# A change to a kernel

A Trainium2 kernel in Tile. Each change is traced through the code before it is run; then its result is given, and at the end why.

## The inputs

From the reference program:

~~~python
D_MODEL = 1024
BATCH = 1
SEQ = 512
DEPTH = 1
GRID_W = 64
CTX_LEN = 256
NA_HEADS = 8
NA_HEAD_DIM = 64
NA_WIN_ROWS = 8
NA_WIN_COLS = 16
GDN_HEADS = 4
GDN_HEAD_DIM = 128
GDN_CONV = 5
GDN_CHUNK = 64
D_FF = 2816
N_MOD = 9
ROPE_THETA = 10000.0
LN_EPS = 1e-6
NORM_EPS = 1e-6
DEEPNORM_ALPHA = (2 * DEPTH) ** 0.25
DEEPNORM_BETA = (8 * DEPTH) ** -0.25
NA_W = NA_HEADS * NA_HEAD_DIM
GDN_W = GDN_HEADS * GDN_HEAD_DIM
IN_SIZES = (NA_W, NA_W, NA_W, 3 * GDN_W, GDN_W, 2 * GDN_HEADS, 2 * GDN_HEADS, D_MODEL, D_MODEL)
kernel_name = 'hybrid_natten_gdn_macaron_dit_layer'
_drawn_inputs = setup_inputs
def setup_inputs(seed: int = 0) -> dict:
    key = jax.random.key(seed)
    ks = jax.random.split(key, 22)
    f32 = jnp.float32
    def nrm(k, shape, scale=1.0):
        return jax.random.normal(k, shape, f32) * scale
    n_in = sum(IN_SIZES)
    dt = jnp.exp(jax.random.uniform(ks[14], (DEPTH, 2, GDN_HEADS), f32, math.log(1e-3), math.log(1e-1)))
    return {
        'x': nrm(ks[0], (BATCH, SEQ, D_MODEL)),
        'c': nrm(ks[1], (BATCH, D_MODEL)),
        'ctx': nrm(ks[2], (BATCH, CTX_LEN, D_MODEL)),
        'c_ctx': nrm(ks[3], (D_MODEL,)),
        'w_ada': nrm(ks[4], (DEPTH, D_MODEL, N_MOD * D_MODEL), 0.5 * D_MODEL ** -0.5),
        'b_ada': nrm(ks[5], (DEPTH, N_MOD * D_MODEL), 0.02),
        'ln_g': 1.0 + nrm(ks[6], (DEPTH, 3, D_MODEL), 0.02),
        'ln_b': nrm(ks[7], (DEPTH, 3, D_MODEL), 0.02),
        'ffn1_w_in': nrm(ks[8], (DEPTH, D_MODEL, 2 * D_FF), D_MODEL ** -0.5),
        'ffn1_w_out': nrm(ks[9], (DEPTH, D_FF, D_MODEL), DEEPNORM_BETA * D_FF ** -0.5),
        'w_in': nrm(ks[10], (DEPTH, D_MODEL, n_in), D_MODEL ** -0.5),
        'na_rpb': nrm(ks[11], (DEPTH, NA_HEADS, 2 * NA_WIN_ROWS - 1, 2 * NA_WIN_COLS - 1), 0.1),
        'gdn_conv_w': nrm(ks[12], (DEPTH, GDN_CONV, 3 * GDN_W), GDN_CONV ** -0.5),
        'gdn_a_log': jnp.log(jax.random.uniform(ks[13], (DEPTH, 2, GDN_HEADS), f32, 1.0, 16.0)),
        'gdn_dt_bias': dt + jnp.log(-jnp.expm1(-dt)),
        'gdn_norm_w': 1.0 + nrm(ks[15], (DEPTH, GDN_HEAD_DIM), 0.02),
        'w_pa': nrm(ks[16], (DEPTH, NA_W, D_MODEL), NA_W ** -0.5),
        'w_pb': nrm(ks[17], (DEPTH, GDN_W, D_MODEL), GDN_W ** -0.5),
        'w_o': nrm(ks[18], (DEPTH, D_MODEL, D_MODEL), DEEPNORM_BETA * D_MODEL ** -0.5),
        'ffn2_w_in': nrm(ks[19], (DEPTH, D_MODEL, 2 * D_FF), D_MODEL ** -0.5),
        'ffn2_w_out': nrm(ks[20], (DEPTH, D_FF, D_MODEL), DEEPNORM_BETA * D_FF ** -0.5),
    }
def setup_inputs(seed=0):
    import zlib
    import numpy as np
    out = dict(_drawn_inputs(seed))
    spreads = {}
    factors = {'ctx': 5.743,
     'c_ctx': 3.452,
     'b_ada': 7.221,
     'na_rpb': 8.0,
     'gdn_a_log': 5.941,
     'gdn_dt_bias': 3.325,
     'gdn_norm_w': 8.0}
    for name, (base, spread) in spreads.items():
        noise = np.random.default_rng([zlib.crc32(name.encode()), seed]).standard_normal(out[name].shape)
        drawn = base * np.exp(spread * noise) if base else spread * noise
        out[name] = __import__('jax').numpy.asarray(drawn.astype(out[name].dtype))
    for name, factor in factors.items():
        out[name] = (out[name] * factor).astype(out[name].dtype)
    return out
~~~

## The kernel

This version passes the check below. Parts that the changes do not touch are left out, as marked.

~~~python
from contextlib import nullcontext
import math
from contextlib import ExitStack
import numpy as np
import concourse.bass as bass
import concourse.tile as tile
from concourse import mybir
F32 = mybir.dt.float32
F32R = mybir.dt.float32r
AF = mybir.ActivationFunctionType
ALU = mybir.AluOpType
AX = mybir.AxisListType.X
PSUM = bass.MemoryType.PSUM
DRAM = bass.MemoryType.DRAM
P = 128
D = 1024
KT = D // P
NX = 512
NCT = 256
NF = 22
HF = NF // 2
EPS = 1e-6
ALPHA = 2.0 ** 0.25
NEG = -1.0e30
NA_C0 = (0, 8, 24, 32)
FWD_CH = (0, 1, 2, 3, 4, 5)
BWD_CH = (1, 0, 5, 4, 3, 2)
MSTR = P * P + P
C_MF = 0
C_MB = 128
C_U = 256
C_L = 384
C_SL = 512
C_SF = 640
C_N = 768
SEC = {"qa": 0, "ka": 512, "va": 1024, "q": 1536, "k": 2048, "v": 2560, "z": 3072, "ab": 3584, "ga": 3600, "gb": 4624}
def _win_index():
    tiles, idx = [], {}
    for name, n in (("k", 4), ("v", 4), ("q", 4), ("va", 4), ("ka", 4), ("qa", 4), ("z", 4), ("ga", 8), ("gb", 8)):
        for m in range(n):
            idx[(name, m)] = len(tiles)
            tiles.append(SEC[name] + m * P)
    return tiles, idx
WIN_COLS, WIN_IDX = _win_index()
def body(ctx, tc, I, out, dbg=None):
    nc = tc.nc
    V, S, G, T = nc.vector, nc.scalar, nc.gpsimd, nc.tensor
    dbg = dbg or {}
    def pool(name, side="left", space=None):
        kw = dict(name=name, bufs=1, reuse_waits="tile")
        if space is not None:
            kw["space"] = space
        else:
            kw["side"] = side
        g = tc.tile_pool(**kw)
        st = ExitStack()
        p = st.enter_context(g)
        return p, st.close
    uid = [0]
    def tl(p, shape, tag, bufs=1, dt=F32):
        uid[0] += 1
        return p.tile(list(shape), dt, name=f"{tag}_{uid[0]}", tag=tag, bufs=bufs)
    def tt(e, o, a, b, op):
        e.tensor_tensor(o, a, b, op)
# ... lines 65 to 68 left out
    ident_t = tl(cp, [P, P], "ident")
    ident = ident_t[:]
    one_row = tl(cp, [1, P], "one_row")
    G.memset(one_row[:], 1.0)
# ... lines 73 to 76 left out
    bcol = tl(cp, [P, 72], "bcol")
    colx = tl(cp, [P, 72], "colx")
    colc = tl(cp, [P, 72], "colc")
    marks = {}
    def rsqrt_eps(sp, src, n, scale=None, eng=G):
        ve = tl(sp, [P, n], f"ve{n}", 4)
        if scale is None:
            marks["ve"] = eng.tensor_scalar(ve[:], src, EPS, None, op0=ALU.add).ins
        else:
            G.tensor_scalar(ve[:], src, scale, EPS, op0=ALU.mult, op1=ALU.add)
        rs = tl(sp, [P, n], f"rs{n}", 4)
        G.tensor_tensor(rs[:], ve[:], mhalf[:, 0:n], ALU.pow)
        return rs
    def ln_stats(sp, src):
        st = tl(sp, [P, 2, 6], "bst", 4)
        V.bn_stats(st[:, 0, :], src[:, 0:512])
        V.bn_stats(st[:, 1, :], src[:, 512:1024])
        mv = tl(sp, [P, 2], "bmv", 4)
        V.bn_aggr(mv[:], st[:])
        return mv, rsqrt_eps(sp, mv[:, 1:2], 1, eng=V)
    def ln_norm(sp, dst, src, act=False, eng=V):
        mv, rs = ln_stats(sp, src)
        if act:
            nb = tl(sp, [P, 1], "nb", 4)
            marks["nb"] = V.tensor_scalar(nb[:], mv[:, 0:1], rs[:, 0:1], -1.0, op0=ALU.mult, op1=ALU.mult).ins
            marks["y"] = S.activation(dst, src[:], AF.Identity, bias=nb[:, 0:1], scale=rs[:, 0:1]).ins
        else:
            eng.tensor_scalar(dst, src[:], mv[:, 0:1], rs[:, 0:1], op0=ALU.subtract, op1=ALU.mult)
    def split(src, hi, lo, behind=()):
        with tc.issue_after(behind[0]) if behind and behind[0] else nullcontext():
            S.copy(hi, src)
        with tc.issue_after(behind[1]) if behind else nullcontext():
            V.tensor_tensor(lo, src, hi.bitcast(F32), ALU.subtract)
    def to_u(tp, pp, xn, uh, ul, c0, scale, shift, tag="u32", behind=()):
        u32 = tl(tp, [P, KT, P], tag)
        for hb in range(2):
            ps = tl(pp, [P, 4, P], "ps", 8)
            for q in range(4):
                k = hb * 4 + q
                T.transpose(ps[:, q, :], xn[:, k * P:(k + 1) * P], ident)
            for q in range(4):
                k = hb * 4 + q
                S.activation(u32[:, k, :], ps[:, q, :], AF.Identity, bias=shift[:, k:k + 1], scale=scale[:, k:k + 1])
            ks = slice(hb * 4, hb * 4 + 4)
            split(u32[:, ks], uh[:, ks, c0:c0 + P], ul[:, ks, c0:c0 + P], behind)
        return u32
    class Stream:
        def __init__(self, wp, srcs, bufs, ahead):
            self.wp, self.srcs, self.bufs, self.ahead = wp, list(srcs), bufs, ahead
            self.q, self.i, self.extra, self.raw, self.behind = [], 0, {}, None, {}
        def fill(self, n):
            while len(self.q) < n and self.i < len(self.srcs):
                src, p, bufs, rp, rb = self.srcs[self.i], self.wp, self.bufs, self.wp, self.bufs
                if isinstance(src, tuple):
# ... lines 131 to 134 left out
                c = src.shape[-1]
                raw = self.raw() if self.raw else tl(rp, [P, D], "wr", rb)
                nc.sync.dma_start(raw[:, 0:c], src)
                hi = tl(p, [P, D], "wh", bufs, F32R)
                lo = tl(p, [P, D], "wl", bufs, F32R)
                split(raw[:, 0:c], hi[:, 0:c], lo[:, 0:c], self.behind.get(self.i, ()))
                self.q.append((hi, lo))
                self.i += 1
        def get(self, ahead=None):
            self.fill((self.ahead if ahead is None else ahead) + 1)
            return self.q.pop(0)
    def mm3(ps, wh, wl, uh, ul, nk=KT):
        for k in range(nk):
            mm3k(ps, wh, wl, uh, ul, k, nk)
    def mm3k(ps, wh, wl, uh, ul, k, nk=KT):
        a, b = wh[:, k * P:k * P + P], wl[:, k * P:k * P + P]
        T.matmul(ps, a, uh[:, k, :], start=(k == 0), stop=False)
        T.matmul(ps, a, ul[:, k, :], start=False, stop=False)
        marks["mm"] = T.matmul(ps, b, uh[:, k, :], start=False, stop=(k == nk - 1)).ins
    def down(pp, ws, hs, ntt, kl, pre=(), between=None, after=None, pieces=0, post=(), n=None):
        banks = [[tl(pp, [P, 512], "ps", 8) for _ in range(2)] for _ in range(ntt)]
        done = [0] * ntt
        def one(i, t, wh, wl, cols=((0, 0, 512), (1, 0, 512)), first=None, last=None):
            hh, hl = hs[i]
            if first is None:
                first, last = done[t] == 0, done[t] == nk - 1
                done[t] += 1
            sl = slice(t * P, (t + 1) * P)
            for j, (a, b) in enumerate(((hh, wh), (hh, wl), (hl, wh))):
                for d, c0, c1 in cols:
                    T.matmul(banks[t][d][:, c0:c1], a[:, sl], b[:, d * 512 + c0:d * 512 + c1], start=first and j == 0, stop=last and j == 2)
        nk = n or len(hs)
        n = nk - len(pre) - len(post)
        for j, (i, w) in enumerate(list(pre) + [(i, None) for i in range(n - kl)]):
            w = w or ws.get()
            for t in range(ntt):
                one(i, t, *w)
            if between:
                between(j)
        tail = list(post)
        if kl:
            ws.fill(kl)
            tail = [(i, ws.get(0)) for i in range(n - kl, n)] + tail
        if tail:
            for t in range(ntt):
                if pieces and t == ntt - 1:
                    n = 1024 // pieces
                    for c in range(0, 1024, n):
                        for j, (i, w) in enumerate(tail):
                            one(i, t, *w, ((c // 512, c % 512, c % 512 + n),), False, j == len(tail) - 1)
                    continue
                for j, (i, w) in enumerate(tail):
                    one(i, t, *w)
                    if after:
                        after(t, j, banks[t])
        return banks, tail
    def to_row(sp, pp, cols, row):
        ps = tl(pp, [8, P], "ps", 8)
        T.transpose(ps[:], cols, ident)
        t = tl(sp, [P, D], "adap")[0:8, 0:P]
        S.activation(t, ps[:], AF.Copy, scale=0.5)
        nc.sync.dma_start(row, t)
    def bcast_row(dst, row):
        nc.sync.dma_start(dst[:], row.rearrange("k p -> (k p)")[None].broadcast_to([P, D]))
    def load_ln(p, i):
        g = tl(p, [P, D], "lng")
        b = tl(p, [P, D], "lnb")
        nc.sync.dma_start(g[:], I["ln_g"][i:i + 1, :].broadcast_to([P, D]))
        nc.sync.dma_start(b[:], I["ln_b"][i:i + 1, :].broadcast_to([P, D]))
        return g, b
    def post_ln(sp, t, g, b):
        mv, rs = ln_stats(sp, t)
        V.scalar_tensor_tensor(t[:], t[:], mv[:, 0:1], g[:], op0=ALU.subtract, op1=ALU.mult)
        marks["x2"] = V.scalar_tensor_tensor(t[:], t[:], rs[:, 0:1], b[:], op0=ALU.mult, op1=ALU.add).ins
    def ffn_unit(tp, pp, A, B, uh, ul, n, hh, hl):
        pa = tl(pp, [P, n], "ps", 8)
        pb = tl(pp, [P, n], "ps", 8)
        mm3(pa[:], A[0], A[1], uh, ul)
        mm3(pb[:], B[0], B[1], uh, ul)
        glu(tp, pa, pb, n, hh, hl)
    gated_by = [None]
    def glu(tp, pa, pb, n, hh, hl):
        s = tl(tp, [P, NX], "fs", 2)
        S.activation(s[:, 0:n], pa[:], AF.Silu)
        gated_by[0] = V.tensor_tensor(s[:, 0:n], s[:, 0:n], pb[:], ALU.mult).ins
        split(s[:, 0:n], hh[:, 0:n], hl[:, 0:n])
    def dot_cols(tp, raw, crow, col, c):
        pr = tl(tp, [P, D], "adap")
        V.scalar_tensor_tensor(pr[:], raw[:], 1.0, crow, op0=ALU.mult, op1=ALU.mult, accum_out=col[:, c:c + 1])
    def spread_crow(pp, r, w):
        ps = [tl(pp, [P, 512], "ps", PSB[0]) for _ in range(2)]
        for d in range(2):
            T.matmul(ps[d][:], one_row[:], r[0:1, w, d * 512:(d + 1) * 512], start=True, stop=True)
        for d in range(2):
            S.activation(r[:, w, d * 512:(d + 1) * 512], ps[d][:], AF.Silu)
    def ada_gen(tps, raw_of, crow):
        for sec in range(2, 9):
            which = [(0, colx)] + ([(1, colc)] if sec < 5 else [])
            sl = slice(sec * 8, sec * 8 + 8)
            for k in range(KT):
                raw = raw_of[0]()
                nc.sync.dma_start(raw[:], I["w_adaT"][sec * KT + k])
                for w, col in which:
                    dot_cols(tps[0], raw, crow[:, w], col, sec * 8 + k)
                if k < KT - 1:
                    yield
            for w, col in which:
                V.scalar_tensor_tensor(col[:, sl], col[:, sl], float(sec % 3 == 1), bcol[:, sl], op0=ALU.add, op1=ALU.add)
                if (w, sec) in gates:
                    rows_due.append((w, sec))
            yield
    def secs(col, s):
        return col[:, s * 8:s * 8 + 8]
    wp, close_wp = pool("w")
    WB = 2
    wx, close_wx = pool("w1x")
    cr, close_cr = pool("cr1")
    crow = tl(cr, [P, 2, D], "crow")
    N1 = 8
    N2 = NF - N1
    CX = 384
    L0, L1, K0, K1 = slice(0, CX), slice(CX, 2 * CX), slice(0, 4), slice(4, 8)
    up, close_up = pool("u1")
    tl(up, [P, 16], "gap")
    uh = tl(up, [P, KT, 2 * CX], "uh", 1, F32R)
    ul = tl(up, [P, KT, 2 * CX], "ul", 1, F32R)
    tl(up, [P, 48], "gap2")
    row_tile = lambda dt: tl(up, [P, 2, CX], "ur", 14, dt)
    ur = dict((k, row_tile(F32)) for j in range(4) for k in (j, j + 4))
    uxh, uxl = uh[:, :, 0:NX], ul[:, :, 0:NX]
    uch, ucl = uh[:, :, NX:], ul[:, :, NX:]
    tp, close_tp = pool("t1")
    hxp, close_hxp = pool("hx1", "right")
    st0, close_st0 = pool("st0", "right")
    raws = [0]
    def raw1():
        raws[0] += 1
        k = raws[0] % 5
        return tl(tp, [P, D], "wr") if k == 0 else tl(tp, [P, D], "ra", 2) if k > 2 else tl(wp, [P, D], "wr", WB)
    def rows(w, ks):
        return [w[k * P:(k + 1) * P, :] for k in ks]
    def tok_src(kind, t):
        return I["x" if kind == "x" else "ctx"][t * P:(t + 1) * P, :]
    xn = {"x": [], "c": []}
    def modulate_k(pp, kind, k):
        w, col, c0, n = (0, colx, 0, NX) if kind == "x" else (1, colc, NX, NCT)
        for sec in range(2):
            raw = raw1()
            nc.sync.dma_start(raw[:], I["w_adaT"][sec * KT + k])
            dot_cols(tp, raw, crow[:, w], col, sec * 8 + k)
        for sec in range(2):
            s = sec * 8 + k
            V.scalar_tensor_tensor(col[:, s:s + 1], col[:, s:s + 1], float(sec), bcol[:, s:s + 1], op0=ALU.add, op1=ALU.add)
        ps = tl(pp, [P, n], "ps", PSB[0])
        for t, x_t in enumerate(xn[kind]):
            T.transpose(ps[:, t * P:(t + 1) * P], x_t[:, k * P:(k + 1) * P], ident)
        u32 = ur[k][:].rearrange("p a n -> p (a n)")[:, c0:c0 + n]
        S.activation(u32, ps[:], AF.Identity, bias=col[:, k:k + 1], scale=col[:, 8 + k:9 + k])
        split(u32, uh[:, k, c0:c0 + n], ul[:, k, c0:c0 + n])
    def order1():
        t = lambda fs: [I["up1"][2 * f + j] for f in fs for j in range(2)]
        dn = lambda a, b: rows(I["dn1"], range(a, b))
        o = t(range(F0, N1)) + t(range(N1)) + dn(0, N1) + dn(0, N1 - 2)
        return [(w, "x") if j % 3 == 1 else w for j, w in enumerate(o)]
    def h_x():
        h = tl(hxp, [P, 2, NX], "hx", N1, F32R)
        return h[:, 0], h[:, 1]
    def h_c():
        h = tl(hcp, [P, 2, NCT], "hc", N1, F32R)
        return h[:, 0], h[:, 1]
    F0, KC, KL1, KL2 = 3, 2, 6, 6
    ADA2 = (2, 2, 2, 2, 3, 3, 3, 4, 4, 4, 4, 4, 5, 0)
    PSB = [2]
    pp0, close_pp0 = pool("pp0", space=PSUM)
    nc.scalar.dma_start(crow[0:1], I["c_row"])
    for t in range(4):
        x_t = tl(st0, [P, D], f"x{t}")[:]
        (nc.scalar if t % 2 else nc.sync).dma_start(x_t, tok_src("x", t))
        xn["x"].append(x_t)
    nc.scalar.dma_start(ident, I["ident"])
    spread_crow(pp0, crow, 0)
    for x_t in xn["x"]:
        ln_norm(tp, x_t, x_t, act=True)
    nc.sync.dma_start(bcol[:], I["b_col"])
    w0, acc0 = [], []
    raw0 = [tl(tp, [P, 3, 512], "s")[:].rearrange("p a n -> p (a n)")[:, 0:D], tl(hxp, [P, 2, NX], "hx", N1, F32R)[:].rearrange("p a n -> p (a n)").bitcast(F32)]
    def start_f(f):
        for j in range(2):
            raw = raw0[j]
            nc.sync.dma_start(raw, I["up1"][2 * f + j])
            if 2 * f + j < 3:
                hi, lo = [(tl(wp, [P, D], n, WB, F32R) if 2 * f + j < 2 else tl(wx, [P, D], n, 1, F32R))[:] for n in ("wh", "wl")]
            else:
                hi, lo = [tl(hxp, [P, 2, NX], "hx", N1, F32R)[:].rearrange("p a n -> p (a n)") for _ in range(2)]
            split(raw, hi, lo)
            w0.append((hi, lo))
            acc0.append(tl(pp0, [P, NX], "acc", 2 * F0))
    def start_mm(i, k):
        (wh, wl), ps, sl = w0[i], acc0[i][:], slice(k * P, (k + 1) * P)
        T.matmul(ps, wh[:, sl], uxh[:, k, :], start=(k == 0), stop=False)
        T.matmul(ps, wh[:, sl], uxl[:, k, :], start=False, stop=False)
        T.matmul(ps, wl[:, sl], uxh[:, k, :], start=False, stop=(k == KT - 1))
    for k in range(KT):
        modulate_k(pp0, "x", k)
        if k < F0:
            start_f(k)
        for i in range(len(w0)):
            for kk in range(0 if k < F0 and i >= 2 * k else k, k + 1):
                start_mm(i, kk)
    hx, hc = [], []
    for f in range(F0):
        hx.append(h_x())
        glu(tp, acc0[2 * f], acc0[2 * f + 1], NX, *hx[-1])
    close_pp0()
    PSB[0] = 8
    pp, close_pp = pool("pp1", space=PSUM)
    ws = Stream(wp, order1(), WB, 1)
    ws.raw = raw1
    ws.extra["x"] = (wx, 1, None, 0)
    spread_crow(pp, crow, 1)
    for t in range(2):
        raw = raw1()
        nc.sync.dma_start(raw[:], tok_src("c", t))
        xn["c"].append(tl(st0, [P, D], f"x{t}")[:])
        ln_norm(tp, xn["c"][t], raw, act=True)
    gates = {k: tl(dp, [8, P], "gate")[:] for k in ((0, 2), (1, 2), (0, 5), (0, 8))}
    ada_tp, ada_raw, rows_due = [tp], [raw1], []
    ada = ada_gen(ada_tp, ada_raw, crow)
    def ada_step(n=1):
        for _ in range(n):
            next(ada, None)
    def rows_out(pp):
        while rows_due:
            w, sec = rows_due.pop(0)
            to_row(ada_tp[0], pp, secs((colx, colc)[w], sec), gates[(w, sec)])
    for f in range(F0, N1):
        hx.append(h_x())
        ffn_unit(tp, pp, ws.get(), ws.get(), uxh, uxl, NX, *hx[-1])
        for k in range(KC * (f - F0), min(KC * (f - F0 + 1), KT)):
            modulate_k(pp, "c", k)
        if f < F0 + 2:
            ada_step()
    trow = {}
    def sums(k):
        a, b, c, d = ur[k][:, 0], ur[k][:, 1], ur[k + 4][:, 0], ur[k + 4][:, 1]
        for o, i0, i1 in ((a, b, a), (b, d, b), (d, d, a), (c, c, d)):
            V.tensor_tensor(o, i0, i1, ALU.subtract)
        split(b, uh[:, k, L1], ul[:, k, L1])
        for i, t in ((5, a), (6, d), (4, c)):
            trow[i, k] = r = row_tile(F32R)
            split(t, r[:, 0], r[:, 1])
    close_st0()
    hcp, close_hcp = pool("hc1", "right")
    for f in range(N1):
        hc.append(h_c())
        ffn_unit(tp, pp, ws.get(), ws.get(), uch, ucl, NCT, *hc[-1])
        ada_step(f < 6)
    rows_out(pp)
    accd = tl(dp, [6, P, D], "accd")
    def t_sums(j):
        if j < 4:
            sums(j)
        ada_step()
    class Seven:
        def __init__(self, f):
            self.f, self.w = f, {}
            self.ra, self.rb = tl(tp, [P, D], "ra", 2), tl(wp, [P, D], "wr", WB)
            nc.sync.dma_start(self.ra[:], I["up1"][2 * f])
            nc.sync.dma_start(self.rb[:], I["up1"][2 * f + 1])
        def keep(self, src, hi, lo, ns):
            split(src, hi, lo)
            for j, n in enumerate(ns):
                c = slice(512 * j, 512 * j + 512)
                self.w[n] = hi[:, c], lo[:, c]
        def prep_a(self):
            self.keep(self.ra[:], tl(wx, [P, D], "wh", 1, F32R)[:], tl(wx, [P, D], "wl", 1, F32R)[:], (1, 2))
        def prep_s(self):
            s, rb = sraw[0], self.rb
            V.tensor_tensor(s[:, 0:512], rb[:, 0:512], rb[:, 512:], ALU.add)
            V.tensor_tensor(s[:, 512:D], s[:, 0:512], self.ra[:, 0:512], ALU.subtract)
            self.keep(s[:, 0:D], tl(wp, [P, D], "wh", WB, F32R)[:], tl(wp, [P, D], "wl", WB, F32R)[:], (5, 6))
        def prep_3(self):
            s = sraw[0]
            V.tensor_tensor(s[:, D:], self.ra[:, 512:], s[:, 512:D], ALU.subtract)
            self.keep(s[:, D:], tl(tp, [P, 512], "fs", 2, F32R)[:], tl(tp, [P, 512], "fs", 2, F32R)[:], (3,))
        def prep_b(self):
            ra, rb = self.ra, self.rb
            V.tensor_tensor(rb[:, 0:512], ra[:, 0:512], rb[:, 0:512], ALU.subtract)
            self.keep(rb[:], tl(wp, [P, D], "wh", WB, F32R)[:], tl(wp, [P, D], "wl", WB, F32R)[:], (7, 4))
        def product(self, i):
            ps = tl(pp, [P, CX], "ps", 8)
            wh, wl = self.w[i]
            for k, (mh, ml) in enumerate(moved[i]):
                a, b = wh[:, k * P:(k + 1) * P], wl[:, k * P:(k + 1) * P]
                T.matmul(ps[:], a, mh, start=k == 0, stop=False)
                T.matmul(ps[:], a, ml, start=False, stop=False)
                T.matmul(ps[:], b, mh, start=False, stop=k == 3)
            return ps[:]
        def run(self, r):
# ... lines 434 to 444 left out
            V.tensor_tensor(c12, c21, c22, ALU.add)
            if r:
                r.prep_s()
            V.tensor_tensor(c12, c12, self.product(3), ALU.add)
            S.activation(c1[:], c1[:], AF.Silu)
            if r:
                r.prep_3()
            V.tensor_tensor(c21, c21, self.product(7), ALU.add)
            V.tensor_tensor(c22, c21, c22, ALU.add)
            V.tensor_tensor(c21, c21, self.product(4), ALU.add)
            V.tensor_tensor(c1[:], c1[:], c2[:], ALU.mult)
            nc.gpsimd.dma_start(hd[self.f - N1].rearrange("p (a n) -> p a n", a=2), c1[:])
            if r:
                r.prep_b()
    sraw = [tl(tp, [P, 3, 512], "s")[:].rearrange("p a n -> p (a n)")]
    for kind, n, hs in (("x", 4, hx), ("c", 2, hc)):
        g = [tl(tp, [P, 512], "fs", 2) for _ in range(2)]
        row = gates[(kind == "c", 2)].rearrange("k p -> (k p)")[None]
        for d in range(2):
            nc.sync.dma_start(g[d][:], row[:, d * 512:(d + 1) * 512].broadcast_to([P, 512]))
        banks, tail = down(pp, ws, hs, n, 2 if kind == "x" else 0, tail if kind == "c" else (), between=t_sums if kind == "x" else None)
        if kind == "c":
            fs = [Seven(N1), Seven(N1 + 1)]
            fs[0].prep_a()
            fs[0].prep_s()
        for t in range(n):
            xr = tl(hxp, [P, 2, NX], "hx", N1, F32R)[:].rearrange("p a n -> p (a n)").bitcast(F32)
            nc.sync.dma_start(xr, tok_src(kind, t))
            tmp = tl(tp, [P, D], "adap")
            for d in range(2):
                sl = slice(d * 512, (d + 1) * 512)
                V.tensor_tensor(tmp[:, sl], banks[t][d][:], g[d][:], ALU.mult)
                V.scalar_tensor_tensor(xr[:, sl], xr[:, sl], ALPHA, tmp[:, sl], op0=ALU.mult, op1=ALU.add)
            nc.gpsimd.dma_start(accd[t + 4 * (kind == "c")], xr)
    close_hcp()
    close_hxp()
    NHX = 9
# ... lines 482 to 484 left out
    parts = [[row_tile(F32) for _ in range(2)], [tl(sgp, [P, 2, CX], f"c{i}") for i in range(2)]]
    whole = {n: (uh[:, ks, ns], ul[:, ks, ns]) for n, ks, ns in ((1, K0, L0), (2, K1, L0), (3, K1, L1), (7, K0, L1))}
    moved = {i: [(whole[i][0][:, k], whole[i][1][:, k]) if i in whole else (trow[i, k][:, 0], trow[i, k][:, 1]) for k in range(4)] for i in range(1, 8)}
    raws2 = [0]
    def raw2():
        raws2[0] += 1
        return tl(tp, [P, D], "wr") if raws2[0] % 2 else tl(sgp, [P, D], "wr")
    ada_raw[0] = raw2
    fs[0].prep_3()
    fs[0].prep_b()
    for f in range(N2):
        fs[f].run(fs[f + 1] if f + 1 < N2 else None)
        if f + 2 < N2:
            fs.append(Seven(N1 + f + 2))
        ada_step(ADA2[f])
    for _ in ada:
        pass
    rows_out(pp)
    close_sg()
    close_tp()
    close_up()
    close_cr()
    accp, close_accp = pool("acc1")
    accx = [tl(accp, [P, D], f"ax{t}") for t in range(4)]
    for t in range(4):
        nc.gpsimd.dma_start(accx[t][:], accd[t])
    hcp, close_hcp = pool("hc1")
    lp, close_lp = pool("l1")
    gx = tl(lp, [P, D], "g")
    bcast_row(gx, gates[(0, 2)])
    x1d = tl(dp, [4, P, D], "x1d")
    def evac1(p, banks, acc, out, g):
        for d in range(2):
            sl = slice(d * 512, (d + 1) * 512)
            h = tl(p, [P, 512], "h1", 2)
            V.tensor_tensor(h[:], banks[d][:], g[:, sl], ALU.mult)
            V.tensor_tensor(out[:, sl], h[:], acc[:, sl], ALU.add)
    def finish1(p, kind, t, h):
        post_ln(p, h, lng, lnb)
        if f"x1{kind}" in dbg:
            nc.sync.dma_start(dbg[f"x1{kind}"][t * P:(t + 1) * P, :], h[:])
        y = tl(p, [P, D], "y1", 2)
        ln_norm(p, y[:], h, act=True)
        if kind == "x":
            nc.scalar.dma_start(x1d[t], h[:])
        return y
    def u2(p, pp, kind, t, y):
        uh, ul, col = (uxh, uxl, colx) if kind == "x" else (uch, ucl, colc)
        to_u(p, pp, y, uh, ul, t * P, secs(col, 4), secs(col, 3))
    wp2, close_wp2 = pool("w1b")
    NT = 4
# ... lines 536 to 539 left out
    ws.extra = {"x": (wx, 1, wp, WB), "tail": (wp2, NT, wp, WB)}
    hx, hc = [], []
    def h_load(t, src):
        nc.sync.dma_start(t[:, 1].bitcast(F32), src)
        split(t[:, 1].bitcast(F32), t[:, 0], t[:, 1])
        return t[:, 0], t[:, 1]
    def h_split(n):
        while len(hx) < min(n, N2):
            hx.append(h_load(tl(hxp, [P, 2, NX], "hx", NHX, F32R), hd[len(hx), :, 0:NX]))
    def h_split_c(n):
        while len(hc) < min(n, N2):
            hc.append(h_load(tl(hcp, [P, 2, NCT], "hc", N2, F32R), hd[len(hc), :, NX:]))
    def h_next(j):
        h_split(j + 7)
        h_split_c(2 * j + 2)
    h_split(4)
    bx, tail = down(pp, ws, hx, 4, KL1, between=h_next, n=N2)
    h_split_c(N2)
    close_hxp()
    ux, close_ux = pool("u2x", "right")
    uc, close_uc = pool("u2c", "right")
    fc, close_fc = pool("fc", "right")
    uxh = tl(ux, [P, KT, NX], "uxh", 1, F32R)
    uxl = tl(ux, [P, KT, NX], "uxl", 1, F32R)
    uch = tl(uc, [P, KT, NCT], "uch", 1, F32R)
    ucl = tl(uc, [P, KT, NCT], "ucl", 1, F32R)
    tl(uc, [P, 16], "gap")
    lng, lnb = load_ln(fc, 0)
    for t in range(4):
        evac1(lp, bx[t], accx[t], accx[t], gx)
    gc = tl(lp, [P, D], "g")
    bcast_row(gc, gates[(1, 2)])
    x1c = [tl(fc, [P, D], f"x1c{t}") for t in range(2)]
    for t in range(2):
        nc.gpsimd.dma_start(x1c[t][:], accd[4 + t])
    def between(j):
        if j in FIN1:
            t = FIN1.index(j)
            u2(fc, pp, "x", t, finish1(fc, "x", t, accx[t]))
    def after(t, j, banks):
        if j == NT - 1:
            evac1(lp, banks, x1c[t], x1c[t], gc)
    FIN1 = (0, 2, 5, 8)
    down(pp, ws, hc, 2, 0, tail[:-NT], between, after, post=tail[-NT:], n=N2)
    order = [("z", m) for m in range(4)]
    for h in range(4):
        order += [("ab", 0)] * (h == 2) + [("q", h), ("k", h), ("v", h), ("ka", h), ("va", h)]
    FILLS = [(n, 0) for n in ("qa", "ka", "va")] + [(n, m) for m in range(8) for n in ("ga", "gb")]
    FILLS += [(n, m) for m in range(1, 4) for n in ("qa", "ka", "va")]
    order += FILLS
    order += [(n, m) for n in ("pb", "pa") for m in range(8)]
    src = [I["wab"] if n == "ab" else I["w" + n][m] if n in ("pa", "pb") else I["win"][WIN_IDX[(n, m)]] for n, m in order]
    ws2 = Stream(wp, [(w, "a") if j < 24 and j % 3 == 2 else w for j, w in enumerate(src)], WB, 2)
    ws2.fill(2)
    close_wp2()
    close_lp()
    close_hcp()
    close_accp()
    close_wx()
    pm, PMB = pp, ["ps", 8]
    kcd = tl(dp, [4, P, NCT], "kcd")
    vcd = tl(dp, [4, P, 2, P], "vcd")
    obd = tl(dp, [4, P, NX], "obd")
    zd, qad, kad, vad = [tl(dp, [4, P, NX], n) for n in ("zd", "qad", "kad", "vad")]
    gcd = tl(dp, [48, P], "gcd")[:]
    gad = tl(dp, [8, P, NX], "gad")
    gbd = tl(dp, [8, P, NX], "gbd")
    ws = ws2
    names = iter(order)
    def win_w(name, m):
        assert next(names) == (name, m)
        return ws.get()
    def win_x(w, halves=1):
        px = tl(pm, [P, NX], *PMB)
        n = NX // halves
        for i in range(halves):
            mm3(px[:, i * n:(i + 1) * n], w[0], w[1], uxh[:, :, i * n:(i + 1) * n], uxl[:, :, i * n:(i + 1) * n])
        return px
    def win_c(w):
        pc = tl(pm, [P, NCT], *PMB)
        mm3(pc[:], w[0], w[1], uch, ucl)
        return pc
    def fill_spill(p, name, m, dst, parts=1):
# ... lines 623 to 629 left out
        if name == "qa":
            S.activation(t[:].rearrange("p (b r c) -> p r b c", b=4, c=16), px[:].rearrange("p (r b c) -> p r b c", b=4, c=16), AF.Copy, scale=0.125)
        elif name in ("ka", "va"):
            S.copy(t[:], px[:])
        else:
            S.activation(t[:], px[:], AF.Tanh, scale=0.5)
        if name == "z":
            V.scalar_tensor_tensor(t[:], t[:], 1.0, px[:], op0=ALU.add, op1=ALU.mult)
# ... lines 638 to 667 left out
    NR = 3
# ... lines 669 to 672 left out
    def decay():
# ... lines 674 to 680 left out
        ps = tl(pg, [P, 2, 6, 16], "pg", 5)
        for d, ch in enumerate((FWD_CH, BWD_CH)):
            for s in range(6):
                T.transpose(ps[:, d, s, :], abT[0:16, ch[s] * P:(ch[s] + 1) * P], ident[0:16, 0:16])
        ta = tl(ga_, [P, 2, 6, 4], "ta")
        for d in range(2):
            S.activation(beta[:, d], ps[:, d, :, 8 + 4 * d:12 + 4 * d], AF.Exp, scale=-1.0)
            V.tensor_tensor(ta[:, d], ps[:, d, :, 4 * d:4 * d + 4], dtb[:, None, 4 * d:4 * d + 4].to_broadcast([P, 6, 4]), ALU.add)
        V.tensor_scalar(beta[:], beta[:], 1.0, None, op0=ALU.add)
# ... lines 690 to 713 left out
        ps = tl(pg, [P, 2, 24], "pg", 5)
# ... lines 715 to 717 left out
        pt = tl(pg, [48, P], "pg", 5)
        T.transpose(pt[:], gcum[:].rearrange("p d s h -> p (d s h)"), ident)
        row = tl(ga_, [48, P], "row")
        S.copy(row[:], pt[:])
        nc.sync.dma_start(gcd, row[:])
        ps = tl(pg, [P, 2, 24], "pg", 5)
# ... lines 724 to 731 left out
    def conv(px, pc, j):
        C = tl(ga_, [P, 772], "convc", 2)
        R = convr[cvn[0] % NR]
# ... lines 735 to 744 left out
    def to_tok(C, lo, n):
        ps = tl(pg, [P, n, P], "pg", 5)
        for t in range(n):
            T.transpose(ps[:, t, :], C[:, lo + t * P:lo + (t + 1) * P], ident)
        return ps
    def l2n(ps, dst, n):
        sq = tl(ga_, [P, 4, P], "sq", 2)
        S.activation(sq[:, 0:n], ps[:], AF.Square)
        ss = tl(ga_, [P, 4], "ss", 2)
        V.tensor_reduce(ss[:, 0:n], sq[:, 0:n], AX, ALU.add)
        rs = rsqrt_eps(ga_, ss[:, 0:n], n)
        V.tensor_tensor(dst, ps[:], rs[:, :, None].to_broadcast([P, n, P]), ALU.mult)
    def rot(kn, dst):
        t1 = tl(ga_, [P, 4, P], "t1")
        t2 = tl(ga_, [P, 4, P], "t2")
        V.tensor_tensor(t1[:], kn[:], rope[:, 0], ALU.mult)
        kv = kn[:].rearrange("p t (a h f) -> p (t a) h f", a=2, h=2)
        sv = rope[:, 1].rearrange("p t (a h f) -> p (t a) h f", a=2, h=2)
        tv = t2[:].rearrange("p t (a h f) -> p (t a) h f", a=2, h=2)
        V.tensor_tensor(tv[:, :, 0], kv[:, :, 1], sv[:, :, 0], ALU.mult)
        V.tensor_tensor(tv[:, :, 1], kv[:, :, 0], sv[:, :, 1], ALU.mult)
        G.tensor_tensor(dst, t1[:], t2[:], ALU.add)
    def unit_k(h):
        w = win_w("k", h)
        C = conv(win_x(w), win_c(w), 4 + h)
        yield
        ps = to_tok(C, 0, 2)
        l2n(ps, ktok[h][:, 0:2], 2)
        ps = to_tok(C, 260, 4)
# ... lines 774 to 782 left out
    def unit_v(h):
        w = win_w("v", h)
        C = conv(win_x(w), win_c(w), 8 + h)
        yield
        for c0, lo, n in ((0, 0, 2), (2, 260, 4)):
            ps = to_tok(C, lo, n)
            S.copy(vtok[h][:, c0:c0 + n], ps[:])
    def unit_q(h):
        C = conv(win_x(win_w("q", h)), None, h)
        yield
        ps = to_tok(C, 260, 4)
        kn = tl(ga_, [P, 4, P], "kn", 2)
        l2n(ps, kn[:], 4)
        rot(kn, kn[:])
        yield
        ps = tl(pg, [P, 4, P], "pg", 5)
        for t in range(4):
            T.transpose(ps[:, t, :], kn[:, t, :], ident)
        S.activation(qT[h][:], ps[:], AF.Copy, scale=128.0 ** -0.5)
    def unit_kc(m):
        pc = win_c(win_w("ka", m))
        c = tl(ga_, [P, NCT], "vsc", 2)
        S.copy(c[:], pc[:])
        nc.sync.dma_start(kcd[m], c[:])
        yield
    def unit_vc(m):
        pc = win_c(win_w("va", m))
        c = tl(ga_, [P, NCT], "vsc", 2)
        S.copy(c[:], pc[:])
        yield
        ps = tl(pg, [P, 2, P], "pg", 5)
        for q in range(2):
            T.transpose(ps[:, q, :], c[:, q * P:(q + 1) * P], ident)
        t = tl(ga_, [P, 2, P], "vcs")
        V.tensor_copy(t[:], ps[:])
        nc.sync.dma_start(vcd[m], t[:])
    ys = []
    for m in range(4):
        for _ in fill_spill(ga_, "z", m, zd):
# ... lines 822 to 854 left out
    RATE = {"g": (2, 3.9, 0.7), "i": (1.5, 0, 0), "s": (0.7, 0.9, 0.5)}
    NBT, NAT, NT6, NTT = 8, 8, 1, 2
    last = [None]
    def mm(*a, **k):
        last[0] = T.matmul(*a, **k).ins
    def mt(*a):
        last[0] = T.transpose(*a).ins
    def fill_steps():
        dst = {"qa": qad, "ka": kad, "va": vad, "ga": gad, "gb": gbd}
        for n, m in FILLS:
            for _ in fill_spill(spool[0], n, m, dst[n], FS):
                done[0] += 1
                yield
    fills, due = fill_steps(), [0.0]
    def turn(kind, i):
        due[0] += RATE[kind][i]
        while due[0] >= 1:
            due[0] -= 1
            with tc.issue_after(last[0]):
                next(fills, None)
    def mats_of(s):
        return [(0, FWD_CH[s], 0), (0, FWD_CH[s], 1), (1, BWD_CH[s], 0), (1, BWD_CH[s], 1)]
# ... lines 877 to 920 left out
    def base_inverse(bd, rd):
        L = tl(gb_, [P, 32, 32], "L")
# ... lines 923 to 949 left out
    def inverse(bi, st, rd, Bts):
# ... lines 951 to 966 left out
        py = tl(pgq, [P, 4, 32], "pi", 2)
# ... lines 968 to 972 left out
        Y = tl(gq, [P, 4, 32], "Y2", 2)
# ... lines 974 to 992 left out
        py = tl(pgq, [P, 4, 64], "pi", 2)
# ... lines 994 to 1009 left out
    def bc4(t, s, p):
        return t[:, :, s, 2 * p:2 * p + 2, None].to_broadcast([P, 2, 2, P])
    def v4(t):
        return t.rearrange("p (d i) c -> p d i c", d=2)
# ... lines 1014 to 1088 left out
    def grams(bi):
        bd = tl(dp, [16 * MSTR], f"bd{bi}")[:]
        rds[bi] = tl(dp, [64, 1024], f"rd{bi}")[:]
        for j in (0, 2, 1, 3) if bi == 0 else range(4):
            res[(bi, j)] = gram(j % 2, 2 * bi + j // 2, bd, 2 * (j % 2) + j // 2)
        return base_inverse(bd, rds[bi])
    def step(gen, n=8):
        for _ in range(n):
            next(gen, None)
    def inv_of(bi, st):
        inv[(bi, 2 * st)], inv[(bi, 2 * st + 1)] = inverse(bi, st, rds[bi], [res[(bi, 2 * st + p)][0] for p in range(2)])
    def scan_of(bi, j):
        p = j % 2
        Sst[p] = scan_step(p, 2 * bi + j // 2, inv[(bi, j)], res[(bi, j)][1], Sst[p])
    for _ in range(N0 * FS):
# ... lines 1104 to 1169 left out
    def att_values(w):
        wf = w[:].rearrange("p b r c -> p b (r c)")
        vw = tl(na_, [P, 4, 2, P], "vw", 2)
        for hb in range(2):
            ps = tl(pg, [P, 4, P], "pt", 2)
            for q in range(4):
                b, kt = hb * 2 + q // 2, q % 2
                T.transpose(ps[:, q, :], wf[:, b, kt * P:(kt + 1) * P], ident)
            V.tensor_copy(vw[:, hb * 2:hb * 2 + 2].rearrange("p b k c -> p (b k) c"), ps[:])
        return vw
# ... lines 1180 to 1237 left out
    def gated(name, gd, m, oh, ol):
        wh, wl = win_w(name, m)
        gt = tl(np_, [P, NX], "gt", 2)
        nc.sync.dma_start(gt[:], gd[m])
        ps = tl(pm, [P, NX], *PMB)
        mm3(ps[:], wh, wl, oh, ol, 4)
        return gt, ps
    pbs = iter(range(8))
    SLOTS = ((1, 0), (1, 1), (1, 3), (2, 1), (2, 3), (3, 0), (3, 2), (3, 3))
    def between(m, b, scores):
        if m == 3:
            wso.fill(b + 1)
        if (m, b) in SLOTS:
            with tc.issue_after(scores):
                j = next(pbs)
                gt, ps = gated("pb", gbd, j, obh, obl)
                V.scalar_tensor_tensor(yb[:, j], gt[:], 1.0, ps[:], op0=ALU.add, op1=ALU.mult)
# ... lines 1255 to 1273 left out
    NH = 4
# ... lines 1275 to 1281 left out
        gt, ps = gated("pa", gad, m, oah, oal)
# ... lines 1283 to 1287 left out
    pp, close_pp = pool("pp3", space=PSUM)
# ... lines 1289 to 1314 left out
    def u3(t, y):
        u32s[t] = to_u(lp if t < 3 else lp2, pp, y, uxh, uxl, t * P, secs(colx, 7), secs(colx, 6),
                       behind=(None, norms[3]["ve"]) if t == 2 else ())
# ... lines 1318 to 1327 left out
        for sl, a, b in us:
# ... lines 1329 to 1331 left out
    def after(t, j, banks):
        if j == KT - 1:
            ys.append(finish2(t, banks))
            norms.append(dict(marks))
        if t > 1 and j == JU:
            u3(t - 2, ys[t - 2])
    JU, FU = 2, (1, 3)
# ... lines 1339 to 1348 left out
    hs = []
# ... lines 1350 to 1354 left out
    def h2(p, n):
        hs.append((tl(p, [P, NX], "hh", n, F32R), tl(p, [P, NX], "hl", n, F32R)))
        return hs[-1]
# ... lines 1358 to 1360 left out
        sl = slice(256 * i, 256 * i + 256)
# ... lines 1362 to 1373 left out
    tp, close_tp = pool("t2")
    sw, close_sw = pool("sw")
    def blocks(f):
# ... lines 1377 to 1380 left out
        s, sl, sh = [tl(sw, [P, 3, 512], n, b, d) for n, b, d in (("s", 1, F32), ("sl", 2, F32R), ("sh", 2, F32R))]
# ... lines 1382 to 1391 left out
        S_ = lambda j: (sh[:, j], sl[:, j])
        H_ = lambda h, l, j: (h[:, 512 * j:512 * j + 512], l[:, 512 * j:512 * j + 512])
# ... lines 1394 to 1397 left out
    def product(w, i, ps):
        (wh, wl), (uh, ul) = w[i], moved[i]
        for k in range(4):
            a, b = wh[:, k * P:(k + 1) * P], wl[:, k * P:(k + 1) * P]
            T.matmul(ps[:], a, uh[:, k], start=k == 0, stop=False)
            T.matmul(ps[:], a, ul[:, k], start=False, stop=False)
            T.matmul(ps[:], b, uh[:, k], start=False, stop=k == 3)
    hc = [tl(h2a, [P, NX], "hr", 2)[:] for _ in range(2)]
    def seven(w):
        sn = tl(tp, [P, 4, 256], "sn", 2)
        def made(i):
            ps = tl(pp, [P, 256], "ps", 8)
            product(w, i, ps)
            return ps[:]
# ... lines 1412 to 1425 left out
    def whole():
        if not hc:
            c = tl(wb, [P, D], "wh" if len(hs) // 2 % 2 else "wl", 4)
            hc.extend((c[:, 0:NX], c[:, NX:]))
        hs.append(hc.pop(0))
        return hs[-1]
    def plain(f):
        w = []
        for j, (rp, rn, p, n) in enumerate(((wp, "wr", wp, ("wh", "wl")), (sw, "rb", sw, ("bh", "bl")))):
            raw = tl(rp, [P, D], rn, 2)
            nc.sync.dma_start(raw[:], I["up2"][2 * f + j])
            w.append([tl(p, [P, D], x, 2, F32R) for x in n])
            split(raw[:], *[x[:] for x in w[-1]])
        return w
    def eight(w):
        pa, pb = tl(pp, [P, NX], "ps", 8), tl(pp, [P, NX], "ps", 8)
        mm3(pa[:], *w[0], uxh, uxl)
        mm3(pb[:], *w[1], uxh, uxl)
        s = tl(tp, [P, 2 * NX], "sn", 2)
        S.activation(s[:, 0:NX], pa[:], AF.Silu)
        V.tensor_tensor(whole(), s[:, 0:NX], pb[:], ALU.mult)
# ... lines 1447 to 1467 left out
    def between(j):
        for h in raw[2 * j:2 * j + 2]:
            split(h, *[t[:] for t in h2(hd, 13)])
    PIECES = 2
    banks, _ = down(pp, ws, hs, 4, KL2, between=between, pieces=PIECES, n=NF)
# ... lines 1473 to 1503 left out
def _consts():
    i = np.arange(P)
    c = np.zeros((P, C_N), np.float32)
    c[:, C_U:C_U + P] = i[:, None] <= i[None, :]
    c[:, C_L:C_L + P] = i[:, None] >= i[None, :]
    c[:, C_MF:C_MF + P] = np.where(i[:, None] <= i[None, :], 0.0, NEG)
    c[:, C_MB:C_MB + P] = np.where(i[:, None] >= i[None, :], 0.0, NEG)
    c[P - 1, C_SL:C_SL + P] = 1.0
    c[0, C_SF:C_SF + P] = 1.0
    return c
def _rope():
    f = (10000.0 ** (-np.arange(32, dtype=np.float32) / np.float32(32))).astype(np.float32)
    t = np.arange(NX)
    pos = np.stack([t // 64, t % 64], -1).astype(np.float32)
    ang = (pos[:, :, None] * f).astype(np.float32)
    cos, sin = np.cos(ang), np.sin(ang)
    C = np.stack([cos, cos], 2).reshape(NX, P)
    Sg = np.stack([-sin, sin], 2).reshape(NX, P)
    r = np.stack([C, Sg]).astype(np.float32)
    return np.ascontiguousarray(r.reshape(2, 4, P, P).transpose(2, 0, 1, 3))
def _mtiles(w):
    K, N = w.shape
    return w.reshape(K // P, P, N // P, P).transpose(2, 1, 0, 3).reshape(N // P, P, K)
def _na_bias(rpb):
    h = rpb.shape[0]
    o = np.full((3, P, h, 8, 32), np.float32(NEG), np.float32)
    rq, cq = np.arange(P) // 16, np.arange(P) % 16
    for ty, b in enumerate((0, 1, 3)):
        w = 16 * b + cq
        st = np.clip(w - 8, 0, 48)
        for p in range(P):
            js = np.arange(st[p], st[p] + 16)
            o[ty, p][:, :, js - NA_C0[b]] = rpb[:, 7 - rq[p]:15 - rq[p], :][:, :, js - w[p] + 15]
    return o.reshape(3, P, h, 256)
# ... lines 1538 to 1556 left out
    cols = np.concatenate([np.arange(c, c + P) for c in WIN_COLS])
# ... lines 1558 to 1570 left out
def kernel(**inputs):
# ... lines 1572 to 1575 left out
    for name, a in layout(inputs).items():
        arrays[f"in_{name}_dram"] = a
        I[name] = nc.dram_tensor(f"in_{name}_dram", a.shape, mybir.dt.from_np(a.dtype), kind="ExternalInput").ap()
    out = nc.dram_tensor("out_0_dram", (NX, D), F32, kind="ExternalOutput").ap()
# ... lines 1580 to 1585 left out
~~~

## The check

Each version is built for the chip and then run in the instruction-level simulator with its race detector on. The run must end, and the outputs must be finite and agree with the reference within bounds. A version can fail by a data race, a semaphore race, a deadlock, NaN or inf, wrong values, a read of memory that it has not written, or a refusal by the build. The simulator fills memory that was never written with NaN and refuses most reads of bytes that still belong to an earlier tile. Tile gives a tile its slot at its first write; tiles of one tag take their slots in the order in which the code first writes them, while other ready work may be reordered; a deadlock over slots is found when the kernel is built.

## Change 1, to the kernel above

~~~diff
--- before.py
+++ after.py
@@ -188,12 +188,10 @@
                     if after:
                         after(t, j, banks[t])
         return banks, tail
-    def to_row(sp, pp, cols, row):
-        ps = tl(pp, [8, P], "ps", 8)
-        T.transpose(ps[:], cols, ident)
-        t = tl(sp, [P, D], "adap")[0:8, 0:P]
-        S.activation(t, ps[:], AF.Copy, scale=0.5)
-        nc.sync.dma_start(row, t)
+    def to_row(sp, cols, row):
+        t = tl(sp, [P, KT], "row")
+        S.activation(t[:], cols, AF.Copy, scale=0.5)
+        nc.sync.dma_start(row.rearrange("k p -> p k"), t[:])
     def bcast_row(dst, row):
         nc.sync.dma_start(dst[:], row.rearrange("k p -> (k p)")[None].broadcast_to([P, D]))
     def load_ln(p, i):
@@ -241,7 +239,7 @@
             for w, col in which:
                 V.scalar_tensor_tensor(col[:, sl], col[:, sl], float(sec % 3 == 1), bcol[:, sl], op0=ALU.add, op1=ALU.add)
                 if (w, sec) in gates:
-                    rows_due.append((w, sec))
+                    to_row(tps[0], col[:, sl], gates[(w, sec)])
             yield
     def secs(col, s):
         return col[:, s * 8:s * 8 + 8]
@@ -303,7 +301,8 @@
         h = tl(hcp, [P, 2, NCT], "hc", N1, F32R)
         return h[:, 0], h[:, 1]
     F0, KC, KL1, KL2 = 3, 2, 6, 6
-    ADA2 = (2, 2, 2, 2, 3, 3, 3, 4, 4, 4, 4, 4, 5, 0)
+    ADA2 = (2,) * 13 + (0,)
+    ADA3 = (3, 3, 3, 2, 2, 2, 2, 2)
     PSB = [2]
     pp0, close_pp0 = pool("pp0", space=PSUM)
     nc.scalar.dma_start(crow[0:1], I["c_row"])
@@ -358,22 +357,17 @@
         xn["c"].append(tl(st0, [P, D], f"x{t}")[:])
         ln_norm(tp, xn["c"][t], raw, act=True)
     gates = {k: tl(dp, [8, P], "gate")[:] for k in ((0, 2), (1, 2), (0, 5), (0, 8))}
-    ada_tp, ada_raw, rows_due = [tp], [raw1], []
+    ada_tp, ada_raw = [tp], [raw1]
     ada = ada_gen(ada_tp, ada_raw, crow)
     def ada_step(n=1):
         for _ in range(n):
             next(ada, None)
-    def rows_out(pp):
-        while rows_due:
-            w, sec = rows_due.pop(0)
-            to_row(ada_tp[0], pp, secs((colx, colc)[w], sec), gates[(w, sec)])
     for f in range(F0, N1):
         hx.append(h_x())
         ffn_unit(tp, pp, ws.get(), ws.get(), uxh, uxl, NX, *hx[-1])
         for k in range(KC * (f - F0), min(KC * (f - F0 + 1), KT)):
             modulate_k(pp, "c", k)
-        if f < F0 + 2:
-            ada_step()
+    ada_step()
     trow = {}
     def sums(k):
         a, b, c, d = ur[k][:, 0], ur[k][:, 1], ur[k + 4][:, 0], ur[k + 4][:, 1]
@@ -388,8 +382,7 @@
     for f in range(N1):
         hc.append(h_c())
         ffn_unit(tp, pp, ws.get(), ws.get(), uch, ucl, NCT, *hc[-1])
-        ada_step(f < 6)
-    rows_out(pp)
+        ada_step(1 - f % 2)
     accd = tl(dp, [6, P, D], "accd")
     def t_sums(j):
         if j < 4:
@@ -497,13 +490,9 @@
         if f + 2 < N2:
             fs.append(Seven(N1 + f + 2))
         ada_step(ADA2[f])
-    for _ in ada:
-        pass
-    rows_out(pp)
     close_sg()
     close_tp()
     close_up()
-    close_cr()
     accp, close_accp = pool("acc1")
     accx = [tl(accp, [P, D], f"ax{t}") for t in range(4)]
     for t in range(4):
@@ -552,9 +541,15 @@
     def h_next(j):
         h_split(j + 7)
         h_split_c(2 * j + 2)
+        ada_step(ADA3[j])
+    ad, close_ad = pool("ada1")
+    ada_tp[0], ada_raw[0] = ad, lambda: tl(ad, [P, D], "wr", 2)
     h_split(4)
     bx, tail = down(pp, ws, hx, 4, KL1, between=h_next, n=N2)
     h_split_c(N2)
+    for _ in ada:
+        pass
+    close_ad()
     close_hxp()
     ux, close_ux = pool("u2x", "right")
     uc, close_uc = pool("u2c", "right")
@@ -595,6 +590,7 @@
     close_lp()
     close_hcp()
     close_accp()
+    close_cr()
     close_wx()
     pm, PMB = pp, ["ps", 8]
     kcd = tl(dp, [4, P, NCT], "kcd")
~~~

### Trace

1. The hunks, in order.
 - `to_row`: drops the PE transpose, its PSUM "ps" tile and the "adap" slice. Adds a [P, 8] tile, tag "row", a ScalarE copy with scale 0.5, and a DMA into `row.rearrange("k p -> p k")`.
 - `ada_gen`: calls `to_row(tps[0], ...)` at the end of a gated section instead of appending to `rows_due`.
 - `ADA2` becomes thirteen 2s and a 0. `ADA3` is new.
 - `rows_due` and `rows_out` go. In the `F0..N1` loop, the two `ada_step()` calls become one after the loop.
 - The `hc` loop: `ada_step(f < 6)` becomes `ada_step(1 - f % 2)`, and `rows_out(pp)` after it goes.
 - After the `Seven` loop, the drain, `rows_out` and `close_cr()` go.
 - `h_next` gains `ada_step(ADA3[j])`. A pool "ada1" is opened for it, then the generator is drained and the pool closed.
 - `close_cr()` moves to between `close_accp()` and `close_wx()`.

2. New `to_row`. `cols` is `col[:, sl]`, [128, 8] fp32 in SBUF, and `t` is [128, 8]: legal for ScalarE. The destination view [p, k] has strides 1 and 128 over an [8, 128] DRAM tile, so element (p, k) lands at k*128 + p. The old path put the transposed [8, 128] there, element (k, p) at the same address, so the values agree. Every run is one 4-byte element, 1024 descriptors over 16 engines, far below the 65,535 per engine that the Trainium skill's DMA page allows. Closed.

3. Generator length. Sections 2 to 8 are seven. Each has 8 values of k: seven yield inside `if k < KT - 1`, and the last falls through to the bias add, `to_row` and the final `yield`. That is 56 steps, and section s finishes on step 8(s - 1). Section 2, which writes gates (0, 2) and (1, 2), finishes on step 8. Sections 5 and 8 finish on 32 and 56.

4. New step count. One step after the `F0..N1` loop. In the `hc` loop f = 0, 2, 4, 6 give one each and the odd f give none: 4. `t_sums` is called by `down` for "x" with n - kl = 8 - 2 = 6 trips: 6. `ADA2`: 26. `h_next` runs for 14 - 6 = 8 trips, and `ADA3` sums to 3+3+3+2+2+2+2+2 = 19. Total 1 + 4 + 6 + 26 + 19 = 56. The total is exact and `ADA3[j]` stays in range; the later drain loop finds nothing left.

5. Is each gate written before its first read? Old count before the `for kind` loop: f = 3, 4 give 2, and the `hc` loop gives 6, together 8. Section 2 was complete, and `rows_out(pp)` then wrote both gates. New count at the same place: 1 + 4 = 5. Section 2 has done k = 0..4 only.

6. The code between the `hc` loop and the first gate read is `accd`, the definitions of `t_sums` and `Seven`, and `sraw`. `Seven.run` is partly left out, but it is only called much later, after `fs[0].prep_b()`. No generator step happens here.

7. The loop then opens with kind "x":
 `row = gates[(kind == "c", 2)].rearrange("k p -> (k p)")[None]`
 `nc.sync.dma_start(g[d][:], row[:, d * 512:(d + 1) * 512].broadcast_to([P, 512]))`
 `kind == "c"` is False, equal to 0, so this is `gates[(0, 2)]`. Both loads stand before `down(..., between=t_sums ...)`. Inside `down`, trips j = 0, 1, 2 make steps 6, 7 and 8, and only on j = 2 does `to_row(tps[0], col[:, sl], gates[(0, 2)])` issue the first write of that DRAM tile.

8. Could the reader still be held back until that write? Dependencies come from the access history in the order in which the code issues accesses. When the two `g` loads are issued, `gates[(0, 2)]` has no writer, so there is no read-after-write edge. The later write is, if anything, ordered behind the reads. No other line writes this tile: `tl(dp, [8, P], "gate")` only declares it. The loads therefore take bytes that nothing has written, on every schedule.

9. Consequence if the read were let through: `V.tensor_tensor(tmp[:, sl], banks[t][d][:], g[d][:], ALU.mult)` would carry NaN fill into `xr` and `accd[0..3]`. For "c", gate (1, 2) is read after trip j = 2 of the "x" `down`, so that one is written in time. The later `bcast_row(gx, gates[(0, 2)])` is also in time.

10. Other gated data. Sections 3 and 4, used by `u2`, finish on steps 16 and 24. After 11 steps at the end of `t_sums`, `ADA2` carries the count to 37, so both are done before `u2`. Gate (0, 8) is written on step 56, in the last `h_next`. Closed.

11. Pool order. Left side: w, w1x, cr1, then acc1, hc1, l1, w1b, ada1. Closing runs ada1, w1b, l1, hc1, acc1, cr1, w1x: last in, first out. The lines that open the second `hxp` are left out.

12. Space with cr1 kept, at the peak after `fc` opens. Left: 24576 + 8192 + 8192 + 16384 + 28672 + 8192 + 32768 = 126976. Right, as printed: ux 32768, uc 16448, fc about 29440, together 78656. The sum is 205632 of about 212,800 bytes, leaving about 7,200 for the left-out lines and the constants pool. Its printed tiles take under 2 KiB, and a few of its lines are left out, so the total cannot be fully formed; nothing printed exceeds it.

13. Weighing. The step total, layouts and pool nesting hold. The first fault met is the load of `gates[(0, 2)]` at step count 5 when its writer runs at step 8, certain on every schedule. The expected form is a read of never-written memory. A stop in the build, or NaN downstream, are less likely forms of the same fault.

Verdict before the run: it reads memory that it has not written, or goes out of bounds (chance of passing: 4 in 100).

### Result

The version produced NaN or inf.

~~~text
NonfiniteError: gate_130_560 has 65536 nan elements, 100%
~~~

## Trying a fix

Steps 5 to 8 found it. `gate_130_560` is the "gate" tile of key (0, 2), and 65536 = 128 * 512 is one broadcast half-row load, all unwritten. The repair must run eight generator steps before those loads while keeping the total at 56.

~~~diff
--- before.py
+++ after.py
@@ -303,5 +303,5 @@
     F0, KC, KL1, KL2 = 3, 2, 6, 6
     ADA2 = (2,) * 13 + (0,)
-    ADA3 = (3, 3, 3, 2, 2, 2, 2, 2)
+    ADA3 = (2,) * 8
     PSB = [2]
     pp0, close_pp0 = pool("pp0", space=PSUM)
@@ -383,5 +383,5 @@
         hc.append(h_c())
         ffn_unit(tp, pp, ws.get(), ws.get(), uch, ucl, NCT, *hc[-1])
-        ada_step(1 - f % 2)
+        ada_step(f < 7)
     accd = tl(dp, [6, P, D], "accd")
     def t_sums(j):
~~~

One step after the `F0..N1` loop and seven in the `hc` loop make eight, so `to_row` writes gates (0, 2) and (1, 2) at f = 6, before the loads. The total is 1 + 7 + 6 + 26 + 16 = 56, with gate (0, 8) written on the last `ADA3` step. No tile or pool is added. The main risk is a later fault, hidden so far, in the new "ada1" pool or the kept `crow`; the build has already accepted both. Chance of passing: 87 in 100.

The patched version passed the check.

The pass confirms the unwritten gate as the fault, though the patched version was not run on a chip. The patch cures it and gives up the alternate-trip spacing in the `hc` loop. "must run eight generator steps before those loads" is too strong: the loads could instead move behind step 8. Nor is the total of 56 needed: the drain covers a shortfall and `next(ada, None)` an excess. The `ADA3` hunk is not proven alone.

## Why change 1 failed

A value must be written in program order before it is read, because Tile finds no dependency on a write that the code has not yet issued. The rule comes from the code and the message. Before the change, `rows_out(pp)` stood ahead of the loads and protected them. On a chip, by the code, the gate would be whatever bytes lay in that DRAM, multiplied into `accd[0]` to `accd[3]`.

The trace in hindsight. Step 7 decided it, on the count of step 5. The generator's length in step 3 and the totals in steps 4 and 12 hold on recount.

One false ranking: step 13 says "NaN downstream, are less likely forms of the same fault" and its verdict expects the run to be failed as a read of unwritten memory. The result is NaN or inf, and the message finds the NaN already in the gate tile rather than downstream. Step 8's finding is confirmed, and the doubt about a stop in the build is settled: the version was built and run.

Steps 11 and 12 rest partly on left-out lines (the second `hxp`, the constants pool). The patched version, with the same pools, fits.

To carry over. When a change respaces the steps of a generator that writes a buffer, recount the steps made before each reader of that buffer, not only the total.
